# Start-up phase: order of the small parameter loads on the sync queue, and how the second adaLN column block (scale 1) is finished on the tensor and vector engines

A Trainium2 kernel in raw Bass, reviewed for correctness before it was run.

## The reference

~~~python
import jax, jax.numpy as jnp
from jax import lax
import numpy as np
D_MODEL = 2048
BATCH = 1
SEQ = 256
DEPTH = 2
N_MIXERS = 2
HEAD_DIM = 128
N_QK_HEADS = D_MODEL // HEAD_DIM
N_V_HEADS = 2 * N_QK_HEADS
QK_DIM = N_QK_HEADS * HEAD_DIM
V_DIM = N_V_HEADS * HEAD_DIM
GDN_CONV_DIM = 2 * QK_DIM + V_DIM
GDN_PROJ_DIM = GDN_CONV_DIM + V_DIM + 4 * N_V_HEADS
SHORT_CONV_WIDTH = 5
CHUNK = 64
CONF_WIDTH = 31
FFN_HIDDEN = (8 * D_MODEL + 3 * 256 - 1) // (3 * 256) * 256
N_GDN_LAYERS = (DEPTH + 1) // 2
N_CONF_LAYERS = DEPTH // 2
RMS_EPS = 1e-6
LN_EPS = 1e-5
L2_EPS = 1e-6
kernel_name = "hybrid_gdn_conformer_encoder"
def rmsnorm(x, w):
    xf = x.astype(jnp.float32)
    y = xf * lax.rsqrt(jnp.mean(xf * xf, axis=-1, keepdims=True) + RMS_EPS)
    return (y * w.astype(jnp.float32)).astype(x.dtype)
def layernorm(x, w, b):
    xf = x.astype(jnp.float32)
    mu = jnp.mean(xf, axis=-1, keepdims=True)
    xc = xf - mu
    y = xc * lax.rsqrt(jnp.mean(xc * xc, axis=-1, keepdims=True) + LN_EPS)
    return (y * w.astype(jnp.float32) + b.astype(jnp.float32)).astype(x.dtype)
def l2norm(x):
    return x * lax.rsqrt(jnp.sum(x * x, axis=-1, keepdims=True) + L2_EPS)
def depthwise_conv(x, w):
    K = w.shape[0]
    return lax.conv_general_dilated(
        x, w[:, None, :].astype(x.dtype), window_strides=(1,),
        padding=[(K // 2, K - 1 - K // 2)],
        dimension_numbers=('NWC', 'WIO', 'NWC'),
        feature_group_count=x.shape[-1])
def chunk_gated_delta_rule(q, k, v, g, beta):
    B, T, H, DK = q.shape
    DV = v.shape[-1]
    N = T // CHUNK
    def chunks(t):
        t = t.reshape((B, N, CHUNK, H) + t.shape[3:])
        return t.transpose((1, 0, 3, 2) + tuple(range(4, t.ndim)))
    q = chunks(q) * (DK ** -0.5)
    k = chunks(k)
    v = chunks(v)
    beta = chunks(beta)
    g = jnp.cumsum(chunks(g), axis=-1)
    idx = jnp.arange(CHUNK)
    incl = idx[:, None] >= idx[None, :]
    strict = idx[:, None] > idx[None, :]
    decay = jnp.exp(jnp.where(incl, g[..., :, None] - g[..., None, :], -jnp.inf))
    k_beta = k * beta[..., None]
    lower = jnp.where(strict, jnp.einsum('nbhid,nbhjd->nbhij', k_beta, k) * decay, 0.0)
    eye = jnp.eye(CHUNK, dtype=lower.dtype)
    rhs = jnp.concatenate([v * beta[..., None], k_beta * jnp.exp(g)[..., None]], axis=-1)
    sol = lax.linalg.triangular_solve(eye + lower, rhs, left_side=True, lower=True)
    u, w = sol[..., :DV], sol[..., DV:]
    a_qk = jnp.einsum('nbhid,nbhjd->nbhij', q, k) * decay
    q_g = q * jnp.exp(g)[..., None]
    g_last = g[..., -1:]
    k_tail = k * jnp.exp(g_last - g)[..., None]
    chunk_decay = jnp.exp(g_last)[..., None]
    def step(S, xs):
        u_i, w_i, a_i, qg_i, kt_i, cd_i = xs
        v_new = u_i - jnp.einsum('bhcd,bhde->bhce', w_i, S)
        o_i = jnp.einsum('bhcd,bhde->bhce', qg_i, S) + jnp.einsum('bhij,bhje->bhie', a_i, v_new)
        S = S * cd_i + jnp.einsum('bhcd,bhce->bhde', kt_i, v_new)
        return S, o_i
    S0 = jnp.zeros((B, H, DK, DV), jnp.float32)
    _, o = lax.scan(step, S0, (u, w, a_qk, q_g, k_tail, chunk_decay))
    return o.transpose(1, 0, 3, 2, 4).reshape(B, T, H, DV)
def gated_deltanet(h, in_w, conv_w, A_log, dt_bias, norm_w, out_w):
    B, T, _ = h.shape
    proj = h @ in_w
    qkv = proj[..., :GDN_CONV_DIM]
    z = proj[..., GDN_CONV_DIM:GDN_CONV_DIM + V_DIM]
    ba = proj[..., GDN_CONV_DIM + V_DIM:].astype(jnp.float32).reshape(B, T, 2, 2, N_V_HEADS)
    qkv = jax.nn.silu(depthwise_conv(qkv, conv_w)).astype(jnp.float32)
    q = qkv[..., :QK_DIM].reshape(B, T, N_QK_HEADS, HEAD_DIM)
    k = qkv[..., QK_DIM:2 * QK_DIM].reshape(B, T, N_QK_HEADS, HEAD_DIM)
    v = qkv[..., 2 * QK_DIM:].reshape(B, T, N_V_HEADS, HEAD_DIM)
    rep = N_V_HEADS // N_QK_HEADS
    q = jnp.repeat(l2norm(q), rep, axis=2)
    k = jnp.repeat(l2norm(k), rep, axis=2)
    beta = jax.nn.sigmoid(ba[:, :, 0])
    g = -jnp.exp(A_log.astype(jnp.float32)) * jax.nn.softplus(ba[:, :, 1] + dt_bias.astype(jnp.float32))
    o_f = chunk_gated_delta_rule(q, k, v, g[:, :, 0], beta[:, :, 0])
    flip = lambda t: jnp.flip(t, axis=1)
    o_b = flip(chunk_gated_delta_rule(flip(q), flip(k), flip(v), flip(g[:, :, 1]), flip(beta[:, :, 1])))
    o = o_f + o_b
    o = rmsnorm(o, norm_w) * jax.nn.silu(z.astype(jnp.float32).reshape(B, T, N_V_HEADS, HEAD_DIM))
    return o.reshape(B, T, V_DIM).astype(h.dtype) @ out_w
def conformer_conv(h, pw1_w, pw1_b, dw_w, dw_b, ln_w, ln_b, pw2_w, pw2_b):
    u = h @ pw1_w + pw1_b
    a, gate = jnp.split(u, 2, axis=-1)
    u = a * jax.nn.sigmoid(gate)
    u = depthwise_conv(u, dw_w) + dw_b
    u = jax.nn.silu(layernorm(u, ln_w, ln_b))
    return u @ pw2_w + pw2_b
def swiglu(h, in_w, out_w):
    gu = h @ in_w
    gate, up = jnp.split(gu, 2, axis=-1)
    return (jax.nn.silu(gate) * up) @ out_w
def setup_inputs(seed: int = 0) -> dict:
    key = jax.random.key(seed)
    ks = iter(jax.random.split(key, 32))
    f32 = jnp.float32
    nrm = lambda shape, s: jax.random.normal(next(ks), shape, f32) * s
    D = D_MODEL
    dt = jnp.exp(jax.random.uniform(next(ks), (N_GDN_LAYERS, 2, N_V_HEADS), f32,
                                    float(np.log(1e-3)), float(np.log(1e-1))))
    return {
        "x": nrm((BATCH, SEQ, D), 1.0),
        "c": nrm((BATCH, D), 1.0),
        "ada_w": nrm((DEPTH, D, 6 * D), 0.5 * D ** -0.5),
        "ada_b": nrm((DEPTH, 6 * D), 0.02),
        "norm_w": 1.0 + nrm((DEPTH, 4, D), 0.1),
        "gdn_in_w": nrm((N_GDN_LAYERS, D, GDN_PROJ_DIM), D ** -0.5),
        "gdn_conv_w": nrm((N_GDN_LAYERS, SHORT_CONV_WIDTH, GDN_CONV_DIM), SHORT_CONV_WIDTH ** -0.5),
        "gdn_A_log": jnp.log(jax.random.uniform(next(ks), (N_GDN_LAYERS, 2, N_V_HEADS), f32, 1.0, 16.0)),
        "gdn_dt_bias": dt + jnp.log(-jnp.expm1(-dt)),
        "gdn_norm_w": 1.0 + nrm((N_GDN_LAYERS, HEAD_DIM), 0.1),
        "gdn_out_w": nrm((N_GDN_LAYERS, V_DIM, D), V_DIM ** -0.5),
        "cf_pw1_w": nrm((N_CONF_LAYERS, D, 2 * D), D ** -0.5),
        "cf_pw1_b": nrm((N_CONF_LAYERS, 2 * D), 0.02),
        "cf_dw_w": nrm((N_CONF_LAYERS, CONF_WIDTH, D), CONF_WIDTH ** -0.5),
        "cf_dw_b": nrm((N_CONF_LAYERS, D), 0.02),
        "cf_ln_w": 1.0 + nrm((N_CONF_LAYERS, D), 0.1),
        "cf_ln_b": nrm((N_CONF_LAYERS, D), 0.02),
        "cf_pw2_w": nrm((N_CONF_LAYERS, D, D), D ** -0.5),
        "cf_pw2_b": nrm((N_CONF_LAYERS, D), 0.02),
        "ffn_in_w": nrm((DEPTH, D, 2 * FFN_HIDDEN), D ** -0.5),
        "ffn_out_w": nrm((DEPTH, FFN_HIDDEN, D), FFN_HIDDEN ** -0.5),
    }
def reference(x, c, ada_w, ada_b, norm_w, gdn_in_w, gdn_conv_w, gdn_A_log, gdn_dt_bias,
              gdn_norm_w, gdn_out_w, cf_pw1_w, cf_pw1_b, cf_dw_w, cf_dw_b, cf_ln_w, cf_ln_b,
              cf_pw2_w, cf_pw2_b, ffn_in_w, ffn_out_w):
    cond = jax.nn.silu(c)
    for i in range(DEPTH):
        mod = (cond @ ada_w[i] + ada_b[i])[:, None, :]
        sh1, sc1, g1, sh2, sc2, g2 = jnp.split(mod, 6, axis=-1)
        h = rmsnorm(x, norm_w[i, 0]) * (1 + sc1) + sh1
        j = i // N_MIXERS
        if i % N_MIXERS == 0:
            h = gated_deltanet(h, gdn_in_w[j], gdn_conv_w[j], gdn_A_log[j], gdn_dt_bias[j],
                               gdn_norm_w[j], gdn_out_w[j])
        else:
            h = conformer_conv(h, cf_pw1_w[j], cf_pw1_b[j], cf_dw_w[j], cf_dw_b[j],
                               cf_ln_w[j], cf_ln_b[j], cf_pw2_w[j], cf_pw2_b[j])
        x = x + (1 + g1) * rmsnorm(h, norm_w[i, 1])
        h = rmsnorm(x, norm_w[i, 2]) * (1 + sc2) + sh2
        h = swiglu(h, ffn_in_w[i], ffn_out_w[i])
        x = x + (1 + g2) * rmsnorm(h, norm_w[i, 3])
    return x
_drawn_inputs = setup_inputs
def setup_inputs(seed=0):
    import zlib
    import numpy as np
    out = dict(_drawn_inputs(seed))
    spreads = {}
    factors = {'cf_pw1_b': 5.313, 'cf_dw_b': 3.037, 'cf_ln_b': 5.366, 'cf_pw2_b': 3.136}
    for name, (base, spread) in spreads.items():
        noise = np.random.default_rng([zlib.crc32(name.encode()), seed]).standard_normal(out[name].shape)
        drawn = base * np.exp(spread * noise) if base else spread * noise
        out[name] = __import__('jax').numpy.asarray(drawn.astype(out[name].dtype))
    for name, factor in factors.items():
        out[name] = (out[name] * factor).astype(out[name].dtype)
    return out
~~~

## The kernel before

This version passed the check below.

Parts that the change does not touch are left out, as marked.

~~~python
import concourse.bass as bass
from concourse import mybir
from contextlib import ExitStack, contextmanager
P = 128
D = 2048
T = 256
TT = T // P
KC = D // P
NSL = 512
KT = 4
TILE = KT * NSL
HQ, HV = 16, 32
QKV = 2 * HQ * P + HV * P
NQKV = QKV // NSL
VD = HV * P
NZ = VD // NSL
TAPS = 5
CTAPS = 31
TAPS_V = (CTAPS // 2,) + tuple(k for k in range(CTAPS) if k != CTAPS // 2)
HID = 5632
GRP = HID // NSL
ADA_AT = (0, 1, 2, 3, 4, 5, 8, 10, 11)
NBLK = T // 32
# ... lines 24 to 42 left out
def build(nc, x_in, c_in, ada_w, ada_b, norm_w, gdn_in_w, gdn_conv_w, gdn_A_log, gdn_dt_bias,
# ... lines 44 to 46 left out
    ALU = mybir.AluOpType
    ACT = mybir.ActivationFunctionType
    AX = mybir.AxisListType.X
    ds = bass.ds
    MUL, ADD, SUB, MIN = ALU.mult, ALU.add, ALU.subtract, ALU.min
    I32 = mybir.dt.int32
    G_QKV = 0
    G_Z = G_QKV + 4 * NQKV
    G_GO = G_Z + 4 * NZ
# ... lines 56 to 59 left out
    S_QKV = 0
    S_Z = S_QKV + NQKV
    S_GO = S_Z + NZ
# ... lines 63 to 67 left out
    with stack:
        def sb(name, shape, dt=F32, at=stack):
            return at.enter_context(nc.sbuf_tensor(name, shape, dt))
        def sem(name):
            return stack.enter_context(nc.semaphore(name))
        def dram(name, shape):
            return nc.dram_tensor(name, shape, F32, kind="Internal").ap()
# ... lines 75 to 88 left out
        NV_NORM, NV_ADAB, NV_C, NV_CONV, NV_DW, NV_CF = 0, 128, 320, 336, 656, 1152
# ... lines 90 to 201 left out
        lnst = sb("lnst", [P, 2, T], at=p4)
        sg4 = sb("sg4", [P, 4, T], at=p4)
        glu = sb("glu", [P, 4, T], at=p4)
        p4.close()
        p3.close()
        h32 = aring3[:, :, :].rearrange("p a (k t) -> p (a k) t", t=T)
        pw2b = ev4[:, :, :, :].rearrange("p a t n -> p (a t n)")
        dwo = y[:, :, :].rearrange("p a (k t) -> p (a k) t", t=T)
        lnsq = aacc3[:, :, :].rearrange("p a (q n) -> p (a q) n", q=2)
        psg = stack.enter_context(nc.psum_tensor("psg", [P, 2, TT, NSL], F32))
        pst = stack.enter_context(nc.psum_tensor("pst", [P, 4, T], F32))
        psn = stack.enter_context(nc.psum_tensor("psn", [P, 4, T], F32))
        ps_w = psg[:, 1, :, :].rearrange("p a (b m) -> p (a b) m", m=P)
        ps_a = pst[:, 0:2, :].rearrange("p a (b m) -> p (a b) m", m=P)
        ps_b = pst[:, 2:4, :].rearrange("p a (b m) -> p (a b) m", m=P)
        ps_n = pst[:, 2, :].rearrange("p (v t m) -> p v t m", v=2, t=TT)
        ps_y = pst[:, 3, :].rearrange("p (v t m) -> p v t m", v=2, t=TT)
        ps_o = psn[:, 0:2, :].rearrange("p a (b m) -> p (a b) m", m=P)
        ps_oT = psn[:, 2:4, :]
        w_land = [sem(f"w_land{i}") for i in range(4)]
        w_hi = sem("w_hi")
        w_lo = sem("w_lo")
        w_used = sem("w_used")
        ps_read = sem("ps_read")
        a_land = [sem(f"a_land{i}") for i in range(2)]
        a0_land = [sem(f"a0_land{i}") for i in range(4)]
        a_used = sem("a_used")
        a_fin = sem("a_fin")
        mod_ok = sem("mod_ok")
        init = sem("init")
        vec_land = sem("vec_land")
        crow_land, crow_tr = sem("crow_land"), sem("crow_tr")
        xt_ok = sem("xt_ok")
        wba_land = sem("wba_land")
        ba_done, ba_T, ba_tr = sem("ba_done"), sem("ba_T"), sem("ba_tr")
        x_land = sem("x_land")
        vec_tr = sem("vec_tr")
        vec_ok = sem("vec_ok")
        cond_ok = sem("cond_ok")
        sq_ok = sem("sq_ok")
        ms_ok = sem("ms_ok")
        rt_ok = sem("rt_ok")
        rs_ok = sem("rs_ok")
        xn_ok = sem("xn_ok")
        pre_tr = sem("pre_tr")
        hf_v, hf_s = sem("hf_v"), sem("hf_s")
        pre_hi = sem("pre_hi")
        pre_lo = sem("pre_lo")
        aff_ok = sem("aff_ok")
        x_up = sem("x_up")
        yq_ok = sem("yq_ok")
        yr_ok = sem("yr_ok")
        yrt_ok = sem("yrt_ok")
        yc_ok = sem("yc_ok")
        tr_done = sem("tr_done")
        conv_done = sem("conv_done")
        tap = sem("tap")
        silu_done = sem("silu_done")
        l2sq_done = sem("l2sq_done")
        nrm_done = sem("nrm_done")
        ln_done = sem("ln_done")
        rn_done = sem("rn_done")
        kn_ready = sem("kn_ready")
        kn_out = sem("kn_out")
        vb_done = sem("vb_done")
        vb_ev = sem("vb_ev")
        zw_done = sem("zw_done")
# ... lines 269 to 275 left out
        cw_land = sem("cw_land")
        gw_land = sem("gw_land")
        c_land, skk_land = sem("c_land"), sem("skk_land")
        c_init = sem("c_init")
        c_v = sem("c_v")
# ... lines 281 to 309 left out
        C_G, C_ROWT, C_ROWS, C_SUB, C_DEC = 5, 13, 14, 17, 21
        C_INV = C_DEC + 2 * 31 + 2
        C_TRI, C_SINV, C_CONST = 5, 7, 22
# ... lines 313 to 319 left out
        def invert(count, js):
            work = sinv[:, :]
            for j in js:
# ... lines 323 to 330 left out
                count.inc(nc.vector.tensor_tensor(to, to, tmp, ADD))
        def rows4(w, r0, n0):
            return w[ds(r0, KT * P), ds(n0, NSL)].rearrange("(j p) n -> p j n", p=P)
        def tile4(ap):
            return ap.rearrange("p (j n) -> p j n", n=NSL)
        gdn_in, gdn_out = gdn_in_w[0], gdn_out_w[0]
        pw1, pw2 = cf_pw1_w[0], cf_pw2_w[0]
        @block.sync
        def _(sp):
            def load_w(g, slot, src, dst=None, unsplit=0, raw=False):
                if raw:
                    sp.wait_ge(w_used, g - 3)
                elif not isinstance(g, int) or g >= 4:
                    sp.wait_ge(w_lo, g - 3 - unsplit)
                sp.dma_start(tile4(wraw[:, slot, :]) if dst is None else dst, src).then_inc(w_land[slot], 16)
            def load_ada(a, ring, flat, k):
                layer, part = flat
                slot = load_ada.slot
                load_ada.slot = 1 - slot
                if not isinstance(a, int) or a >= 2:
                    sp.wait_ge(a_used, a - 1)
                sp.dma_start(ring[:, slot, :], ada_w[layer][ds(k * P, P), ds(part * D, D)]).then_inc(a_land[slot], 16)
            load_ada.slot = 0
            def load_ada0(a):
                if a >= 4:
                    sp.wait_ge(a_used, a - 3)
                sp.dma_start(aring0[:, a % 4, :], ada_w[0][a % KC * P:(a % KC + 1) * P, a // KC * D:(a // KC + 1) * D]
                             ).then_inc(a0_land[a % 4], 16)
            sp.dma_start(crow, c_in.rearrange("a (k p) -> (a k) p", p=P)).then_inc(crow_land, 16)
            for a in range(4):
                load_ada0(a)
            sp.wait_ge(init, 3)
            for r0, src in ((0, norm_w.rearrange("l n (k p) -> (l n k) p", p=P)),
                            (1, ada_b[0:1].rearrange("a (k p) -> (a k) p", p=P)),
                            (2, ada_b[1:2].rearrange("a (k p) -> (a k) p", p=P))):
                sp.dma_start(stage[0:src.shape[0], r0, :], src).then_inc(vec_land, 16)
            conv_rows = gdn_conv_w[0].rearrange("k (b p) -> (k b) p", p=P)
            for n in range(3):
                r = min(P, conv_rows.shape[0] - n * P)
                sp.dma_start(stage[0:r, 4 + n, :], conv_rows[n * P:n * P + r, :]).then_inc(vec_land, 16)
            dw_rows = cf_dw_w[0].rearrange("k (b p) -> (k b) p", p=P)
            for n in range(4):
                r = min(P, dw_rows.shape[0] - n * P)
                sp.dma_start(stage[0:r, 7 + n, :], dw_rows[n * P:n * P + r, :]).then_inc(vec_land, 16)
            r0 = 0
            for src in (cf_pw1_b, cf_dw_b, cf_ln_w, cf_ln_b):
                s = src.rearrange("a (k p) -> (a k) p", p=P)
                sp.dma_start(stage[r0:r0 + s.shape[0], 11, :], s).then_inc(vec_land, 16)
                r0 += s.shape[0]
            sp.dma_start(x[:, :, :], x_in[0].rearrange("(t p) d -> p t d", p=P)).then_inc(x_land, 16)
            for a in range(4, 2 * KC):
                load_ada0(a)
                if a == 16:
                    for j in range(4):
                        sp.dma_start(gwb[:, j, :], gdn_norm_w[0].partition_broadcast(P)).then_inc(gw_land, 16)
                    for n, src in enumerate((gdn_A_log, gdn_dt_bias)):
                        sp.dma_start(alog[:, n, :], src[0].rearrange("a b -> (a b)").partition_broadcast(P)).then_inc(c_land, 16)
                if a == 20:
                    sp.dma_start(wba.rearrange("p (j n) -> p j n", n=P),
                                 gdn_in[:, QKV + VD:QKV + VD + P].rearrange("(j p) n -> p j n", p=P)).then_inc(wba_land, 16)
            def load_qkv(s):
                for j in range(4):
                    load_w(G_QKV + 4 * s + j, (G_QKV + j) % 4, rows4(gdn_in, j * KT * P, s * NSL))
                    if j == 2:
                        load_ada(32 + s, aring, (0, 2), s)
            load_qkv(0)
            load_qkv(1)
            with sp.Fori(0, NQKV // 2 - 1) as i:
                for s in range(2):
                    load_qkv(2 * i + s + 2)
            inv_view = d_inv.rearrange("(h t q) s i j -> h t q i s j", t=TT, q=4)
            def load_qk(h):
                sp.dma_start(qk[:, 0, :], d_qkn[ds(HQ + h, 1)].rearrange("a p t -> p (a t)")).then_inc(qk_land, 16)
                sp.dma_start(qk[:, 1, :], d_qkn[ds(h, 1)].rearrange("a p t -> p (a t)")).then_inc(qk_land, 16)
            def load_rr(h):
                sp.dma_start(rr[:, :, :].rearrange('p c t -> p (c t)'), d_rr[ds(h, 1)].rearrange("a c t -> (a c t)").partition_broadcast(P)).then_inc(rr_land, 16)
            def load_v(h):
                sp.dma_start(vt[:, :, :, :].rearrange("p t a m -> p t (a m)"),
                             d_v[:, :, ds(2 * P * h, 2 * P)].rearrange("t p n -> p t n")).then_inc(v_land, 16)
            def load_z(h):
                sp.dma_start(zt[:, :, :, :].rearrange("p t a m -> p t (a m)"),
                             d_z[:, :, ds(2 * P * h, 2 * P)].rearrange("t p n -> p t n")).then_inc(z_land, 16)
            def load_inv(h):
                for t in range(TT):
                    for q in range(4):
                        sp.dma_start(inv[32 * q:32 * q + 32, :, t, 32 * q:32 * q + 32],
                                     inv_view[ds(h, 1), t, q].rearrange("a i s j -> (a i) s j")).then_inc(inv_land, 16)
            def core_loads(h):
                if h + 2 < HQ:
                    sp.wait_ge(kq_done, h + 2)
                    load_qk(h + 2)
                    sp.wait_ge(ex_done, h + 2)
                    load_rr(h + 2)
                if 1 <= h <= HQ:
                    if h > 1:
                        sp.wait_ge(og_done, h - 1)
                    else:
                        sp.wait_ge(z_out, 16 * NZ)
                    load_z(h - 1)
# ... lines 430 to 434 left out
            def store_inv():
                sp.wait_ge(c_v, C_INV)
                for part, to in ((slice(0, 16), inv_out0), (slice(16, P), inv_out)):
                    for (s0, s1), src in (((2, 6), sinv[:, :]), ((6, 8), sdec[:, 0:2]), ((0, 2), sdec[:, 2:4])):
                        sp.dma_start(d_inv[part, s0:s1].rearrange("p s i j -> p (s i j)"),
                                     src[part].rearrange("p s i j -> p (s i j)")).then_inc(to, 16)
            for z in range(NZ):
                for j in range(4):
                    load_w(G_Z + 4 * z + j, (G_Z + j) % 4, rows4(gdn_in, j * KT * P, QKV + z * NSL))
                if z == 5:
                    sp.wait_ge(silu_done, 16)
# ... lines 446 to 449 left out
            store_inv()
            load_w(G_GO, G_GO % 4, rows4(gdn_out, 0, 0))
            sp.wait_ge(rr_out, 16 * 8)
            sp.wait_ge(w_lo, G_GO - 2)
# ... lines 454 to 466 left out
            def load_ada2(m):
                load_ada(48 + m, aring2, (0, 3 + m // KC), m % KC)
            for j in range(1, 8):
                load_w(G_GO + j, (G_GO + j) % 4, rows4(gdn_out, j * KT * P, 0))
# ... lines 471 to 519 left out
            sp.wait_ge(t_a, 4)
            sp.dma_start(pw2b, cf_pw2_b[0].partition_broadcast(P)).then_inc(pb_land, 16)
            with sp.Fori(1, 4) as n:
                for j in range(4):
# ... lines 524 to 530 left out
        def _(pe):
            mm = nc.tensor.matmul
            def tr(dst, src):
                return nc.tensor.transpose(dst, src, ident[:, :])
            unsplit = [0]
            def tile32(g, slot, ps, a, kcs, first, last, ready):
                pe.wait_ge(w_land[slot], 4 * (g - slot) + 16)
                pe.wait_ge(*ready)
                for j, kc in enumerate(kcs):
                    for t in range(TT):
                        i = mm(ps[:, t, :], a[:, kc, t * P:(t + 1) * P], wraw[:, slot, j * NSL:(j + 1) * NSL],
                               start=first and j == 0, stop=last and j == len(kcs) - 1)
                i.then_inc(w_used, 1)
            def tile(g, slot, ps, a_hi, a_lo, kcs, first, last, width=NSL, ready=None):
                pe.wait_ge(w_hi, g + 1 - unsplit[0])
                if ready:
                    pe.wait_ge(*ready)
                for j, kc in enumerate(kcs):
                    wh = whi[:, slot, j * width:(j + 1) * width]
                    for n, a in enumerate((a_hi, a_lo)):
                        for t in range(TT):
                            mm(ps[:, t, 0:width], a[:, kc, t * P:(t + 1) * P], wh,
                               start=first and j + n == 0, stop=False)
                pe.wait_ge(w_lo, g + 1 - unsplit[0])
                for j, kc in enumerate(kcs):
                    wl = wlo[:, slot, j * width:(j + 1) * width]
                    for t in range(TT):
                        i = mm(ps[:, t, 0:width], a_hi[:, kc, t * P:(t + 1) * P], wl, start=False,
                               stop=last and j == len(kcs) - 1)
                i.then_inc(w_used, 1)
            def pre(n, src):
                for q in range(4):
                    if q == 0:
# ... lines 564 to 567 left out
                    for j in range(4):
                        for t in range(TT):
                            i = tr(ps[:, j, t * P:(t + 1) * P], src[:, t, (4 * q + j) * P:(4 * q + j + 1) * P])
                    i.then_inc(pre_tr, 1)
            def fin(a_end, acc):
                pe.wait_ge(a_used, a_end)
                for kc in range(KC):
                    i = mm(psn[:, 0, kc:kc + 1], acc[:, kc * P:(kc + 1) * P], ones[:, 0:1], start=True, stop=True)
                i.then_inc(a_fin, 1)
            pe.wait_ge(init, 2)
            pe.wait_ge(crow_land, 16)
            nc.tensor.transpose(psn[:, 3, 0:KC], crow, ident[0:KC, 0:KC]).then_inc(crow_tr, 1)
            pe.wait_ge(init, 4)
            pe.wait_ge(vec_land, 16 * 14)
            pe.wait_ge(sq_ok, 2)
            vps = psg[:, :, :, :].rearrange("p a b n -> p (a b n)")
            for n in range(12):
                if n != 3:
                    i = tr(vps[:, n * P:(n + 1) * P], stage[:, n, :])
            i.then_inc(vec_tr, 1)
            pe.wait_ge(xn_ok, TT)
            pe.wait_ge(cond_ok, 1)
            for q in range(4):
                if q >= 2:
                    pe.wait_ge(xt_ok, q - 1)
                for j in range(4):
                    for t in range(TT):
                        i = tr((pst, psn)[q % 2][:, j, t * P:(t + 1) * P], y1[:, t, (4 * q + j) * P:(4 * q + j + 1) * P])
                i.then_inc(pre_tr, 1)
            pe.wait_ge(xt_ok, 4)
            fin(KC, aacc[:, 0, :])
            pe.wait_ge(mod_ok, 1)
            pe.wait_ge(a_used, 2 * KC - 1)
            last = 2 * KC - 1
            for kc in range(KC):
                if kc == 0:
                    pe.wait_ge(a0_land[last % 4], 16 * (last // 4 + 1))
                i = mm(psn[:, 0, kc:kc + 1], aring0[:, last % 4, kc * P:(kc + 1) * P], cond[:, KC - 1:KC], start=True, stop=False)
                if kc == KC - 1:
                    i.then_inc(a_used, 1)
                i = mm(psn[:, 0, kc:kc + 1], aacc[:, 1, kc * P:(kc + 1) * P], ones[:, 0:1], start=False, stop=True)
            i.then_inc(a_fin, 1)
            def gate_cols():
                pe.wait_ge(wba_land, 16)
                pe.wait_ge(mod_ok, 2)
                for kc in range(KC):
                    if kc % 4 == 0:
                        pe.wait_ge((hf_v, hf_s)[kc // 4 % 2], kc // 8 + 1)
                    i = mm(psn[:, 0, :], wba[:, kc * P:(kc + 1) * P], xT[:, kc, :], start=kc == 0, stop=kc == KC - 1)
                i.then_inc(ba_done, 1)
            def gate_turn():
                pe.wait_ge(ba_T, 1)
                for t in range(TT):
                    i = tr(psn[:, 1, t * P:(t + 1) * P], baT[:, t * P:(t + 1) * P])
                i.then_inc(ba_tr, 1)
            def qkv_slice(s, par, lag1, lag2, after={}):
                S = S_QKV + s
                for j in range(4):
                    if j == 0 and (not isinstance(S, int) or S >= 2):
                        pe.wait_ge(ps_read, S - 1)
                    tile(G_QKV + 4 * s + j, (G_QKV + j) % 2, psg[:, (1 + par) % 2], h_hi, h_lo,
                         range(4 * j, 4 * j + 4), j == 0, j == 3,
                         ready=(pre_lo, j + 1) if isinstance(s, int) and s == 0 else None)
                    lags(s, par, j, lag1, lag2)
                    if j in after:
                        after[j]()
            def lags(s, par, j, lag1, lag2):
                if j == 0 and lag1:
                    pe.wait_ge(ps_read, S_QKV + s)
                    if not isinstance(s, int) or s >= 2:
                        pe.wait_ge(conv_done, s - 1)
                    for b in range(4):
                        for t in range(TT):
                            i = tr(pst[:, b, t * P:(t + 1) * P], ev[:, 1 - par, t, b * P:(b + 1) * P])
                    i.then_inc(tr_done, 1)
                if j == 1 and lag2 == "n":
# ... lines 644 to 646 left out
                    for b in range(2):
                        i = mm(psn[:, 2 * b:2 * b + 2, :], ones[:, :], sq[:, 2 * b:2 * b + 2, :], start=True, stop=True)
                    i.then_inc(nrm_done, 1)
                if j == 1 and lag2 == "v":
# ... lines 651 to 659 left out
            def gate_sums():
# ... lines 661 to 664 left out
                for d in range(2):
                    g = bt[:, 2, :, 64 + 32 * d:96 + 32 * d]
                    mm(incl[:, :, 32 * d:32 * d + 32], tri[:, 2 * d, :], g, start=True, stop=True)
                    i = mm(cross[:, :, 32 * d:32 * d + 32], tri[:, 2 * d + 1, :], g, start=True, stop=True)
                i.then_inc(c_p, 1)
            def gate_rows():
# ... lines 671 to 674 left out
            def kk(n):
                pe.wait_ge(kst_land, 16 * (n + 1))
                pe.wait_ge(vb_ev, n + 1)
                for b in range(4):
                    for t in range(TT):
                        k = kst[:, b, t * P:(t + 1) * P]
                        i = mm(psn[:, b, t * P:(t + 1) * P], k, k, start=True, stop=True)
                i.then_inc(kk_done, 1)
            qkv_slice(0, 0, False, None, {1: gate_cols, 2: gate_turn})
# ... lines 684 to 694 left out
            def z_slice(z, par, lag1=False, lag2=None, first=False):
                S = S_Z + z
# ... lines 697 to 714 left out
            def step(h):
                par, b = h % 2, h - 1
                M, A, B, C = h + 1 < HQ, h < HQ, 0 <= b < HQ, 0 <= h - 2
# ... lines 718 to 811 left out
            for n in range(4):
                pe.wait_ge(ps_read, S_GO + n - 1)
                for j in range(8):
                    tile(G_GO + 8 * n + j, (G_GO + j) % 2, psg[:, (S_GO + n) % 2], o_hi, o_lo,
                         range(4 * j, 4 * j + 4), j == 0, j == 7, ready=(osp_lo, j + 1))
                    if n == 1 and j == 7:
                        fin(64, aacc2)
            pe.wait_ge(mod_ok, 4)
            fin(80, aacc2)
            def ffn(f, g0, s0, n_pre):
# ... lines 822 to 842 left out
                with pe.Fori(0, (GRP - 1) // 2) as i:
                    for s in range(2):
# ... lines 845 to 847 left out
                        outs(n - 1, S + 1, 1, g + 4, 0)
                        def last(j):
                            if f == 0 and s == 1 and j == 2:
                                pe.wait_ge(mod_ok, 5 + i)
                                fin(102 + 18 * i, aacc3[:, 1, :])
                        sl(S + 5, (1, 0), g + 8, whole, h_hi3, h_lo3, after=last)
                turn(GRP - 1)
                pe.wait_ge(mod_ok, 10 + f)
                fin(176 + 16 * f, aacc3[:, 0, :])
                outs(GRP - 1, s0 + 2 + 6 * (GRP - 1), 0, g0 + 8 + 12 * (GRP - 1), 0)
            pre(1, y)
            ffn(0, G_F0, S_F0, 1)
            pre(2, y)
            def turn2(ready, src, dst, done, free):
                pe.wait_ge(*ready)
                if free:
# ... lines 864 to 919 left out
        def _(dve):
            tt, ts, stt = nc.vector.tensor_tensor, nc.vector.tensor_scalar, nc.vector.scalar_tensor_tensor
            unsplit = [0]
            def lo(g, j):
                dve.wait_ge(w_hi, g + 1 - unsplit[0])
                tt(wlo[:, j % 2, :], wraw[:, j % 4, :], whi[:, j % 2, :].bitcast(F32), SUB).then_inc(w_lo, 1)
            def ada(a, par, ring, acc, k, first=False):
                dve.wait_ge(a_land[par], 8 * (a - 2 * KC - par) + 16)
                c = cond[:, ds(k, 1)]
                if first:
                    ts(acc, ring[:, par, :], c, None, MUL).then_inc(a_used, 1)
                else:
                    dve.wait_ge(a_used, a)
                    stt(acc, ring[:, par, :], c, acc, MUL, ADD).then_inc(a_used, 1)
            def mod_add(n, flat):
                dve.wait_ge(a_fin, n)
                tt(mod[:, ds(flat, 1), :].rearrange("p a k -> p (a k)"), psn[:, 0, 0:KC],
                   vec[:, ds(NV_ADAB + flat * KC, KC)], ADD).then_inc(mod_ok, 1)
            def pre(n, xn, hi, lo_, hfb, mods, low0, weights=None):
                dve.wait_ge(mod_ok, mods)
                stt(aff[:, n, :], mod[:, 3 * n + 1, :], 1.0, vec[:, NV_NORM + 2 * n * KC:NV_NORM + (2 * n + 1) * KC],
                    ADD, MUL).then_inc(aff_ok, 1)
# ... lines 942 to 950 left out
                if hi is None:
                    for q in (0, 2):
                        dve.wait_ge(pre_tr, 4 * n + q + 1)
                        for j in range(4):
                            kc = 4 * q + j
                            i = ts(hfb[:, kc, :], pst[:, j, :], aff[:, n, kc:kc + 1], mod[:, 3 * n, kc:kc + 1], MUL, ADD)
                        i.then_inc(hf_v, 1)
                    return
                def low(q):
                    dve.wait_ge((hf_v, hf_s)[q % 2], 2 * n + q // 2 + 1)
                    dve.wait_ge(pre_hi, (0, 4, 8, 8)[n] + q + 1)
                    tt(lo_[:, 4 * q:4 * q + 4, :], hfb[:, q % 2], hi[:, 4 * q:4 * q + 4, :].bitcast(F32),
                       SUB).then_inc(pre_lo, 1)
                for q in (0, 2):
# ... lines 965 to 967 left out
                    for j in range(4):
                        kc = 4 * q + j
                        i = ts(hfb[:, 0, j, :], pst[:, j, :], aff[:, n, kc:kc + 1], mod[:, 3 * n, kc:kc + 1], MUL, ADD)
                    i.then_inc(hf_v, 1)
                    if q == 0 and weights:
# ... lines 973 to 976 left out
            def post_col(n, j, yb, cw):
                dve.wait_ge(yq_ok, 8 * n + 2 * j + 2)
                yj = yb[:, :, j * NSL:(j + 1) * NSL]
                tt(yj, yj, cw[:, j * NSL:(j + 1) * NSL].unsqueeze(1).broadcast_to([P, TT, NSL]), MUL).then_inc(yc_ok, 1)
            def post(n, yb, cw):
                r = st[:, 2 * n + 1, :]
                dve.wait_ge(yq_ok, 8 * (n + 1))
                nc.vector.tensor_reduce(r, spart[:, :, :], axis=AX, op=ADD).then_inc(yr_ok, 1)
                dve.wait_ge(yr_ok, 3 * n + 1)
                ts(r, r, 1.0 / D, RMS_EPS, MUL, ADD).then_inc(yr_ok, 1)
                post_col(n, 3, yb, cw)
                dve.wait_ge(yrt_ok, n + 1)
                nc.vector.reciprocal(r, r).then_inc(yr_ok, 1)
                dve.wait_ge(yr_ok, 3 * n + 3)
                dve.wait_ge(yc_ok, 4 * (n + 1))
                for t in range(TT):
                    stt(x[:, t, :], yb[:, t, :], st[:, 2 * n + 1, t:t + 1], x[:, t, :], MUL, ADD).then_inc(x_up, 1)
            def cw_col(n, mods):
                dve.wait_ge(mod_ok, mods)
                stt(cwc[:, n, :], mod[:, 3 * n + 2, :], 1.0,
                    vec[:, NV_NORM + (2 * n + 1) * KC:NV_NORM + (2 * n + 2) * KC], ADD, MUL).then_inc(cwc_ok, 1)
            dve.wait_ge(cond_ok, 1)
            for n in range(2):
                for k in range(KC):
                    a = KC * n + k
                    if a == 2 * KC - 1:
                        break
                    if a == 12:
                        for t in range(TT):
                            dve.wait_ge(rt_ok, t + 1)
                            nc.vector.reciprocal(st[:, 0, t:t + 1], st[:, 0, t:t + 1]).then_inc(rs_ok, 1)
                    dve.wait_ge(a0_land[a % 4], 16 * (a // 4 + 1))
                    if k == 0:
                        ts(aacc[:, n, :], aring0[:, a % 4, :], cond[:, k:k + 1], None, MUL).then_inc(a_used, 1)
                    else:
                        dve.wait_ge(a_used, a)
                        stt(aacc[:, n, :], aring0[:, a % 4, :], cond[:, k:k + 1], aacc[:, n, :], MUL, ADD).then_inc(a_used, 1)
            dve.wait_ge(vec_ok, 1)
            mod_add(1, 0)
            mod_add(2, 1)
            dve.wait_ge(mod_ok, 2)
            stt(aff[:, 0, :], mod[:, 1, :], 1.0, vec[:, NV_NORM:NV_NORM + KC], ADD, MUL).then_inc(aff_ok, 1)
            dve.wait_ge(aff_ok, 1)
            def scaled(q):
                for j in range(4):
                    kc = 4 * q + j
                    i = ts(xT[:, kc, :], xT[:, kc, :], aff[:, 0, kc:kc + 1], mod[:, 0, kc:kc + 1], MUL, ADD)
                i.then_inc(hf_v, 1)
            def low(q):
                dve.wait_ge((hf_v, hf_s)[q % 2], q // 2 + 1)
                dve.wait_ge(pre_hi, q + 1)
                tt(h_lo[:, 4 * q:4 * q + 4, :], xT[:, 4 * q:4 * q + 4, :], h_hi[:, 4 * q:4 * q + 4, :].bitcast(F32),
                   SUB).then_inc(pre_lo, 1)
            scaled(0)
            scaled(2)
            low(0)
            lo(G_QKV, G_QKV)
            low(1)
            lo(G_QKV + 1, G_QKV + 1)
            low(2)
            low(3)
            pr = Tally(c_v)
            flat = "p a b -> p (a b)"
            def dvh(ap):
                return ap.rearrange("p (d h v) -> p d v h", d=2, v=2)
            def dv(ap):
                return ap.rearrange("p (d v) h -> p d v h", d=2)
            def gate_a():
                dve.wait_ge(c_land, 32)
                dve.wait_ge(ba_tr, 1)
                bap = psn[:, 1, :].rearrange("p (t c) -> p t c", t=TT)
                pr.inc(nc.vector.tensor_copy(bt[:, 0, :, 0:64], bap[:, :, 0:64]))
                pr.inc(tt(bt[:, 0, :, 64:128], bap[:, :, 64:128], alog[:, 1:2, :].broadcast_to([P, TT, 64]), ADD))
                pr.wait(dve)
                pr.inc(ts(bt[:, 0, :, 64:128], bt[:, 0, :, 64:128], -1.0, None, MUL))
# ... lines 1052 to 1054 left out
            def gate_b():
# ... lines 1056 to 1058 left out
                pr.wait(dve)
                pr.inc(tt(bt[:, 2, :, 64:128], bt[:, 2, :, 64:128], alog[:, 0:1, :].broadcast_to([P, TT, 64]), MUL))
                assert pr.n == C_G
            def gate_c():
# ... lines 1063 to 1068 left out
                for t in range(TT):
                    r = rowsT[:, t, :].rearrange("p (d v k h) -> p d v k h", d=2, v=2, k=2)
                    pr.inc(tt(r[:, :, :, 0, :], dvh(incl[:, t]), dvh(bt[:, 2, t, 0:64]), ADD))
                    pr.inc(nc.vector.tensor_copy(r[:, :, :, 1, :], dvh(incl[:, t])))
                assert pr.n == C_ROWT
# ... lines 1074 to 1077 left out
            def decay():
# ... lines 1079 to 1081 left out
                for d in range(2):
                    pr.inc(tt(sdec[:, 2 * d:2 * d + 2],
                              sr4[:, 2 * d:2 * d + 2, 0, :].unsqueeze(3 - d).broadcast_to([P, 2, 32, 32]),
                              sr4[:, 2 * d:2 * d + 2, 1, :].unsqueeze(2 + d).broadcast_to([P, 2, 32, 32]), SUB))
# ... lines 1086 to 1182 left out
            def step(h):
                par, b = h % 2, h - 1
                M, A, B, C = h + 1 < HQ, 0 <= h < HQ, 0 <= b < HQ, 0 <= h - 2
# ... lines 1186 to 1239 left out
                if A:
                    dve.wait_ge(tn_done, h + 1)
                    for d in range(2):
                        f, s = first(d), slot_of(0, 2 * d)
                        tt(tnb[f], ps_n[f], inv[f, s:s + 2, :, f], ADD).then_inc(tn_ok, 1)
                    dve.wait_ge(t_done, 2 * h + 2)
                    for d in range(2):
# ... lines 1247 to 1290 left out
            def ffn(f, g0, s0):
# ... lines 1292 to 1294 left out
                def mul(n, S, g_end):
                    dve.wait_ge(w_used, g_end)
                    dve.wait_ge(ps_read, S)
                    if f or not isinstance(n, int):
                        dve.wait_ge(g_tr, nm + n)
                    tt(gg[:, :, :], psg[:, (s0 + 1) % 2], sg[:, :, :], MUL).then_inc(ps_read, 1)
                def g_low(n):
                    dve.wait_ge(g_hi_ok, nm + n + 1)
                    tt(g_lo[:, :, :], pst[:, :, :], g_hi[:, :, :].bitcast(F32), SUB).then_inc(g_lo_ok, 1)
                def y_sum(S, g_end, par, j, n):
                    dve.wait_ge(w_used, g_end)
                    yj = y[:, :, j * NSL:(j + 1) * NSL]
                    dve.wait_ge(ps_read, S)
                    tt(yj, psg[:, (s0 + par) % 2], yj, ADD).then_inc(ps_read, 1)
                for j in range(8):
                    if j >= 2:
# ... lines 1311 to 1482 left out
        def _(act):
# ... lines 1484 to 1534 left out
            act.wait_ge(crow_tr, 1)
            av(cond[:, :], psn[:, 3, 0:KC], ACT.Silu).then_inc(cond_ok, 1)
            act.wait_ge(init, 7)
            act.wait_ge(x_land, 16)
# ... lines 1539 to 1596 left out
            def evac(s, par):
                act.wait_ge(w_used, G_QKV + 4 * s + 4)
                if not isinstance(s, int) or s:
                    act.wait_ge(ps_read, S_QKV + s)
# ... lines 1601 to 1670 left out
            def step(h):
                par, b = h % 2, h - 1
                M, A, B, C = h + 1 < HQ, 0 <= h < HQ, 0 <= b < HQ, 0 <= h - 2
# ... lines 1674 to 1759 left out
            def ffn(f, g0, s0):
# ... lines 1761 to 1789 left out
                S = s0 + 2 + 6 * (GRP - 1)
# ... lines 1791 to 1865 left out
        def _(pool):
# ... lines 1867 to 1871 left out
            ms(stage[:, :, :], 0.0).then_inc(init, 1)
            ms(ones[:, :], 1.0).then_inc(init, 1)
            for n, e in enumerate((L2_EPS, RMS_EPS, 1.0)):
                ms(epsr[:, n:n + 1], e).then_inc(init, 1)
# ... lines 1876 to 1925 left out
            store_v(5)
            pool.wait_ge(a_used, 48)
            pr.inc(ms(sinv[:, :], 0.0))
            pr.wait(pool)
            pr.inc(ms(sinv[:, :].rearrange("p c i j -> p c (i j)")[:, :, 0:1024:33], 1.0))
            assert pr.n == C_SINV
            store_v(6)
            pool.wait_ge(gw_land, 64)
            store_z(0, 0)
            store_v(7)
            store_z(1, 1)
            pool.wait_ge(a_fin, 3)
            for kind, value in ((0, -1.0), (1, float(P) ** -0.5)):
                pr.inc(ms(masks[:, :, kind], value))
# ... lines 1940 to 1959 left out
            def cw(n, dst, ready):
                pool.wait_ge(cwc_ok, n + 1)
                pool.dma_start(d_cw[n].rearrange("(k p) -> p k", p=P), cwc[:, n, :],
                               allow_slow_non_contiguous=True).then_inc(cw_out, 16)
                pool.wait_ge(cw_out, 16 * (n + 1))
                pool.wait_ge(*ready)
                pool.dma_start(dst[:, :], d_cw[n].partition_broadcast(P)).then_inc(cw_land, 16)
            nr = Tally(ors_done)
            for h in range(2, HQ + 2):
# ... lines 1969 to 1983 left out
_INS = ["x", "c", "ada_w", "ada_b", "norm_w", "gdn_in_w", "gdn_conv_w", "gdn_A_log", "gdn_dt_bias", "gdn_norm_w",
        "gdn_out_w", "cf_pw1_w", "cf_pw1_b", "cf_dw_w", "cf_dw_b", "cf_ln_w", "cf_ln_b", "cf_pw2_w", "cf_pw2_b",
        "ffn_in_w", "ffn_out_w"]
def kernel(**inputs):
# ... lines 1988 to 1992 left out
    for name in _INS:
        a = np.ascontiguousarray(inputs[name])
        arrays["in_" + name] = a
        args.append(nc.dram_tensor("in_" + name, a.shape, mybir.dt.from_np(a.dtype), kind="ExternalInput").ap())
    shape = tuple(inputs["x"].shape)
    args.append(nc.dram_tensor("out_x", shape, mybir.dt.float32, kind="ExternalOutput").ap())
# ... lines 1999 to 2002 left out
~~~

## The change

The change shortens the path from the last adaLN weight tile to the first modulated activations. The gate weights, the `A_log`/`dt_bias` rows and the norm-weight broadcasts leave the `ada_w` stream and are issued among and after the first QKV weight tiles, so they no longer delay the last `ada_w` tile. On the tensor engine the column sums of the 15 accumulated tiles now go to `psn[:, 0]` without waiting for the last tile, whose product goes to `psn[:, 2]`. The vector engine adds the bias to the first part early, in the unused `NV_C` columns of `vec`, and adds the last tile's part when it arrives.

~~~diff
--- before.py
+++ after.py
@@ -231,9 +231,9 @@
         init = sem("init")
         vec_land = sem("vec_land")
         crow_land, crow_tr = sem("crow_land"), sem("crow_tr")
         xt_ok = sem("xt_ok")
-        wba_land = sem("wba_land")
+        wba_land, half_ok = sem("wba_land"), sem("half_ok")
         ba_done, ba_T, ba_tr = sem("ba_done"), sem("ba_T"), sem("ba_tr")
         x_land = sem("x_land")
         vec_tr = sem("vec_tr")
         vec_ok = sem("vec_ok")
@@ -379,22 +379,24 @@
                 r0 += s.shape[0]
             sp.dma_start(x[:, :, :], x_in[0].rearrange("(t p) d -> p t d", p=P)).then_inc(x_land, 16)
             for a in range(4, 2 * KC):
                 load_ada0(a)
-                if a == 16:
-                    for j in range(4):
-                        sp.dma_start(gwb[:, j, :], gdn_norm_w[0].partition_broadcast(P)).then_inc(gw_land, 16)
-                    for n, src in enumerate((gdn_A_log, gdn_dt_bias)):
-                        sp.dma_start(alog[:, n, :], src[0].rearrange("a b -> (a b)").partition_broadcast(P)).then_inc(c_land, 16)
-                if a == 20:
-                    sp.dma_start(wba.rearrange("p (j n) -> p j n", n=P),
-                                 gdn_in[:, QKV + VD:QKV + VD + P].rearrange("(j p) n -> p j n", p=P)).then_inc(wba_land, 16)
             def load_qkv(s):
                 for j in range(4):
                     load_w(G_QKV + 4 * s + j, (G_QKV + j) % 4, rows4(gdn_in, j * KT * P, s * NSL))
                     if j == 2:
                         load_ada(32 + s, aring, (0, 2), s)
-            load_qkv(0)
+            for j in range(4):
+                load_w(G_QKV + j, (G_QKV + j) % 4, rows4(gdn_in, j * KT * P, 0))
+                if j == 1:
+                    sp.dma_start(wba.rearrange("p (j n) -> p j n", n=P),
+                                 gdn_in[:, QKV + VD:QKV + VD + P].rearrange("(j p) n -> p j n", p=P)).then_inc(wba_land, 16)
+                    for n, src in enumerate((gdn_A_log, gdn_dt_bias)):
+                        sp.dma_start(alog[:, n, :], src[0].rearrange("a b -> (a b)").partition_broadcast(P)).then_inc(c_land, 16)
+                if j == 2:
+                    load_ada(32, aring, (0, 2), 0)
+            for j in range(4):
+                sp.dma_start(gwb[:, j, :], gdn_norm_w[0].partition_broadcast(P)).then_inc(gw_land, 16)
             load_qkv(1)
             with sp.Fori(0, NQKV // 2 - 1) as i:
                 for s in range(2):
                     load_qkv(2 * i + s + 2)
@@ -599,15 +601,14 @@
             pe.wait_ge(mod_ok, 1)
             pe.wait_ge(a_used, 2 * KC - 1)
             last = 2 * KC - 1
             for kc in range(KC):
-                if kc == 0:
-                    pe.wait_ge(a0_land[last % 4], 16 * (last // 4 + 1))
-                i = mm(psn[:, 0, kc:kc + 1], aring0[:, last % 4, kc * P:(kc + 1) * P], cond[:, KC - 1:KC], start=True, stop=False)
-                if kc == KC - 1:
-                    i.then_inc(a_used, 1)
-                i = mm(psn[:, 0, kc:kc + 1], aacc[:, 1, kc * P:(kc + 1) * P], ones[:, 0:1], start=False, stop=True)
+                i = mm(psn[:, 0, kc:kc + 1], aacc[:, 1, kc * P:(kc + 1) * P], ones[:, 0:1], start=True, stop=True)
             i.then_inc(a_fin, 1)
+            pe.wait_ge(a0_land[last % 4], 16 * (last // 4 + 1))
+            for kc in range(KC):
+                i = mm(psn[:, 2, kc:kc + 1], aring0[:, last % 4, kc * P:(kc + 1) * P], cond[:, KC - 1:KC], start=True, stop=True)
+            i.then_inc(a_used, 1)
             def gate_cols():
                 pe.wait_ge(wba_land, 16)
                 pe.wait_ge(mod_ok, 2)
                 for kc in range(KC):
@@ -1012,9 +1013,13 @@
                         dve.wait_ge(a_used, a)
                         stt(aacc[:, n, :], aring0[:, a % 4, :], cond[:, k:k + 1], aacc[:, n, :], MUL, ADD).then_inc(a_used, 1)
             dve.wait_ge(vec_ok, 1)
             mod_add(1, 0)
-            mod_add(2, 1)
+            dve.wait_ge(a_fin, 2)
+            tt(vec[:, NV_C:NV_C + KC], psn[:, 0, 0:KC], vec[:, NV_ADAB + KC:NV_ADAB + 2 * KC], ADD).then_inc(half_ok, 1)
+            dve.wait_ge(half_ok, 1)
+            dve.wait_ge(a_used, 2 * KC)
+            tt(mod[:, 1, :], psn[:, 2, 0:KC], vec[:, NV_C:NV_C + KC], ADD).then_inc(mod_ok, 1)
             dve.wait_ge(mod_ok, 2)
             stt(aff[:, 0, :], mod[:, 1, :], 1.0, vec[:, NV_NORM:NV_NORM + KC], ADD, MUL).then_inc(aff_ok, 1)
             dve.wait_ge(aff_ok, 1)
             def scaled(q):
~~~

## The check

The check is the build for the chip, then a run in the instruction-level simulator with its race detector on. The run must end, and the outputs must be finite and agree with the reference within bounds. The ways it can end:

A. it passes
B. a data race: two accesses to the same memory (SBUF, PSUM or DRAM) that nothing orders, a PSUM bank conflict among them
C. a semaphore race: a wait that different increments can meet, or an increment or clear that is not ordered with a wait and can change what the wait sees
D. deadlock or hang: instructions wait on each other for ever, whether the build finds the cycle, the simulator stops, or the run times out
E. NaN or inf turns up in an output or on the way
F. wrong values: finite, but they differ from the reference by more than the check allows
G. a read of memory that was never written or still holds another tile's data, or an access out of bounds
H. the build refuses the kernel: no space, an operand or instruction that the hardware rules do not allow, or a check of the builder such as low-precision accumulation
I. the chip stops the program with an error

## The review, before the run

**PSUM banks.** `psn` is `[P, 4, T]` in fp32, so rows 0–1 fill one 2 KiB bank and rows 2–3 the next. The new overlap is the vector engine reading `psn[:, 0, 0:KC]` after `a_fin` reaches 2, while the tensor engine writes `psn[:, 2, kc:kc+1]`. These are different banks, so the PSUM page's same-bank collision rule is not met.

Before the writes, `psn` held the `y1` transposes for q = 1 and 3. `pe.wait_ge(xt_ok, 4)` covers their readers. `psn[:, 0]` is rewritten only after `pe.wait_ge(mod_ok, 1)`, which follows the read in `mod_add(1, 0)`.

Afterwards `gate_cols` writes `psn[:, 0, :]` only after `mod_ok` 2. That increment comes from the instruction that reads `psn[:, 2]`, and it follows the `psn[:, 0]` read through `half_ok`. Slice 0 passes `False, None` for its lags. The first norm sums in `psn[:, 2:4]` therefore come later on the tensor queue, past the same wait.

**Accumulate flags.** Every column is now one matmul with `start=True, stop=True`. Clearing the bank's written bits costs nothing, because no open group remains there. All 16 columns and 128 partitions of `psn[:, 2, 0:KC]` are written before the read.

**`a_used`.** The vector engine supplies increments 1–31, since its loop breaks at a = 31. The tensor engine waits for 31 before supplying number 32 on its last read of `aring0[:, 3]`. The vector engine waits for 32 before any `ada(32, …)` increment, so no other increment can meet that wait. `load_ada(32)` still waits for 31 and `load_ada(33)` for 32. `a_fin` still rises once here, so later waits such as `fin(48…)`'s consumers and `pool.wait_ge(a_fin, 3)` keep their counts.

**`a0_land[3]`.** Tiles 3, 7, …, 31 give eight increments of 16, which is 128. The wait is `16 * (31 // 4 + 1)` = 128.

**`aacc[:, 1]`.** It is read after `a_used` 31, meaning a = 30 is complete. Later vector writes to it follow the wait on `a_fin` 2.

**Scratch in `vec`.** This place deserves the least trust, because the evacuation of `vec` is not shown. `NV_C` spans columns 320–335, between the ada bias (128–319) and the conv weights (336 on). Block 3 of `stage` is skipped by `if n != 3`, and `cond` comes from `psn[:, 3, 0:KC]`, so no visible code uses those columns. The write follows `vec_ok`, and the read back follows `dve.wait_ge(half_ok, 1)`. That wait gives the explicit completion order that the VectorE page requires for a read after a write on one engine.

**Moved loads.** Moving a DMA later on one queue keeps every predecessor it had. Consumers use the same totals: `wba_land` 16, `c_land` 32, `gw_land` 64.

A new cycle would need `c_land` or `wba_land` to block something that raises `a_used` to 28. After a = 12 the vector loop waits only on `a0_land` and `a_used`. The old issue at a = 16 already required `a_used` 13, hence `rt_ok`, so no `c_land` wait can precede `rt_ok` on the scalar queue. The first four weight loads have no wait, since g < 4. `gwb` sits behind `load_ada(32)`, which needs only 31, and its pool wait is far later. The unrolled slice 0 still calls `load_ada` once, so the slot parity for slice 1 on is unchanged.

**Order of waits across engines.** The tensor engine waits for `mod_ok` 1, the vector engine for `a_fin` 2, then for `a_used` 32. The tensor engine reaches both increments without needing the vector engine again. There is no cycle.

**Numerics.** (sum of 15 + bias) + last replaces (last + sum of 15) + bias, in fp32. The bias slice `NV_ADAB+KC : NV_ADAB+2*KC` is flat index 1, and the result goes to `mod[:, 1, :]` as before.

**Build.** One more semaphore is allocated. The shapes are `[P, 16]` throughout, and each vector add has one PSUM input.

Chances: A 91%, B 3%, C 1%, D 2%, E 0.5%, F 1%, G 0.5%, H 0.7%, I 0.3%.

Forecast: A

## The result

The version passed the check.

## An earlier try

An earlier version of this change failed with a data race:

~~~text
PsumBankConflict: PSUM bank conflict (core 0): DVE READ(psn) and the earlier PE WRITE(psn) both use PSUM bank 6, partitions 0-31, and nothing orders them: the earlier instruction is PE instruction #85 and engine DVE is only synchronized with PE instructions through #76. Two engines may not access one 2048-byte PSUM bank within the same 32-partition quadrant at the same time, reads included and whether or not their bytes overlap (here partitions 0-127 on PE and 0-127 on DVE): the bank is one single-ported RAM per partition and the hardware does not arbitrate. On trn2 the NEFF runs to completion and NRT reports TRAINIUM_NC_ERROR_TYPE_PSUM_COLLISION (NRT_EXEC_COMPLETED_WITH_ERR, code 1004), a colliding read can return corrupted data and a colliding Activation or DVE write is mostly dropped; measured for every pairing of a PE write, an Activation read or write and a DVE read or write in one block, clean across quadrants and across banks. Order the two with a semaphore wait, or put them on different banks. (neuron-cc's scheduler fences such pairs, in a pass concourse does not run; Tile serializes the accesses to each PSUM bank.)
[cut]
~~~

From that version to this one:

~~~diff
--- before.py
+++ after.py
@@ -600,19 +600,19 @@
             fin(KC, aacc[:, 0, :])
             pe.wait_ge(mod_ok, 1)
             pe.wait_ge(a_used, 2 * KC - 1)
             last = 2 * KC - 1
             for kc in range(KC):
                 i = mm(psn[:, 0, kc:kc + 1], aacc[:, 1, kc * P:(kc + 1) * P], ones[:, 0:1], start=True, stop=True)
             i.then_inc(a_fin, 1)
             pe.wait_ge(a0_land[last % 4], 16 * (last // 4 + 1))
             for kc in range(KC):
-                i = mm(psn[:, 1, kc:kc + 1], aring0[:, last % 4, kc * P:(kc + 1) * P], cond[:, KC - 1:KC], start=True, stop=True)
+                i = mm(psn[:, 2, kc:kc + 1], aring0[:, last % 4, kc * P:(kc + 1) * P], cond[:, KC - 1:KC], start=True, stop=True)
             i.then_inc(a_used, 1)
             def gate_cols():
                 pe.wait_ge(wba_land, 16)
                 pe.wait_ge(mod_ok, 2)
                 for kc in range(KC):
                     if kc % 4 == 0:
                         pe.wait_ge((hf_v, hf_s)[kc // 4 % 2], kc // 8 + 1)
                     i = mm(psn[:, 0, :], wba[:, kc * P:(kc + 1) * P], xT[:, kc, :], start=kc == 0, stop=kc == KC - 1)
                 i.then_inc(ba_done, 1)
@@ -1012,19 +1012,19 @@
                     else:
                         dve.wait_ge(a_used, a)
                         stt(aacc[:, n, :], aring0[:, a % 4, :], cond[:, k:k + 1], aacc[:, n, :], MUL, ADD).then_inc(a_used, 1)
             dve.wait_ge(vec_ok, 1)
             mod_add(1, 0)
             dve.wait_ge(a_fin, 2)
             tt(vec[:, NV_C:NV_C + KC], psn[:, 0, 0:KC], vec[:, NV_ADAB + KC:NV_ADAB + 2 * KC], ADD).then_inc(half_ok, 1)
             dve.wait_ge(half_ok, 1)
             dve.wait_ge(a_used, 2 * KC)
-            tt(mod[:, 1, :], psn[:, 1, 0:KC], vec[:, NV_C:NV_C + KC], ADD).then_inc(mod_ok, 1)
+            tt(mod[:, 1, :], psn[:, 2, 0:KC], vec[:, NV_C:NV_C + KC], ADD).then_inc(mod_ok, 1)
             dve.wait_ge(mod_ok, 2)
             stt(aff[:, 0, :], mod[:, 1, :], 1.0, vec[:, NV_NORM:NV_NORM + KC], ADD, MUL).then_inc(aff_ok, 1)
             dve.wait_ge(aff_ok, 1)
             def scaled(q):
                 for j in range(4):
                     kc = 4 * q + j
                     i = ts(xT[:, kc, :], xT[:, kc, :], aff[:, 0, kc:kc + 1], mod[:, 0, kc:kc + 1], MUL, ADD)
                 i.then_inc(hf_v, 1)
             def low(q):
~~~

## Which parts matter

Each of these was run through the same check:

- the change without its part at lines 383 to 390 (from `if a == 16:`) of the kernel before: failed with a data race ("RaceCondition: Single-core race (core 0) / READ(ev) without proper synchronization with prior op WRITE(ev) that updates wba_land to 32, but this READ only waited on wba_land >= 16. The prior op is SDMA packets on HWDGE queue of SP (qSPDynamicHW) engines 0,1,2,3,4,5,6,7,8,9,10,11,12,13,14,15 (#57 on engine 0). / Prior Instruction I-138 :  SP DMACopy out=[dt.float32@ev_set:[[2048, 128], [128, 16], [1, 128]]] in=[dt.float32@in_gdn_in_w_set+12288:[[12416, 128], [1589248, 16], [1, 128]]] queue=qSPDynamicHW mode=Copy oob_is_err=True cce_op=AluOpType.bypass sin")
- the change without its part at lines 396 to 396 (from `load_qkv(0)`) of the kernel before: deadlocked ("DeadlockException: Deadlock detected! / simulate(): machine quiescent with 14 timeline(s) still parked — deadlock: /   core 0 I-14089: parked on SemWait { wait: SyncWait { sync_type: semaphore, id: 172, ant_name: Some("c_v"), wait_mode: sem_ge_imm, wait_value: Some(3), wait_reg: None }, receive_overhead_ns: 8 }")
- the change without its part at lines 603 to 610 (from `if kc == 0:`) of the kernel before: gave wrong values ("output 0 (1, 256, 2048): relative error 8.101e-01 (under 2e-2 is asked for); farthest at (0, 108, 1058): -5.954899311065674 for 5.865757465362549")

## Why

**Banks of `psn`.** `psn` is `[P, 4, T]` in fp32, so a row takes 1 KiB. Rows 0 and 1 share one 2 KiB bank, and rows 2 and 3 share the next. The vector engine reads `psn[:, 0, 0:KC]` as soon as `a_fin` is 2, and the tensor engine may then be writing the last tile's columns. No semaphore orders that pair, so only the row keeps them apart.

The earlier try decides this. It differs only in writing and reading `psn[:, 1]` instead of `psn[:, 2]`, and it failed with a conflict on bank 6. Its numbers fit a count from one of the tensor engine's transposes and matmuls:

- 1 transpose of `crow`, 11 of `stage` and 32 of `y1` make 44.
- `fin(KC, aacc[:, 0, :])` brings the count to 60.
- The `aacc[:, 1]` loop brings it to 76, the matmul that raises `a_fin` to 2.
- #85 is then the ninth last-tile matmul, kc = 8.

**Use of the two banks before and after.**

- Row 2 was last written by the transposes of `y1` at q = 3, j = 2. `pe.wait_ge(xt_ok, 4)` stands before anything overwrites it.
- `gate_cols` writes row 0 only after `pe.wait_ge(mod_ok, 2)`. The vector add that raises `mod_ok` to 2 is the read of row 2, and it comes after the read of row 0 through `half_ok`.

**The sum itself.** `dve.wait_ge(a_used, 2 * KC)` is met by 31 vector increments and one from the last matmul on `psn[:, 2]`. Every column is a closed group, `start=True, stop=True`, so clearing a bank's written bits costs nothing.

The run with the old matmul loop put back shows that the new vector adds need the new matmul loops. That loop puts the whole sum in `psn[:, 0]` and nothing new in `psn[:, 2]`. The vector engine then adds old transposes of `y1`, which are finite. The relative error was 8.101e-01.

**The moved loads.** Each must be issued exactly once.

With the old loads left in, `wba` is loaded twice. `wba_land` goes to 32 while `pe.wait_ge(wba_land, 16)` passes at 16, and the detector reports the race.

With `load_qkv(0)` put back, the loads are issued nowhere. In code order, the sync queue then holds no load that raises `wba_land` or `c_land`. On the tensor queue, `gate_cols` opens with `pe.wait_ge(wba_land, 16)`. On the vector queue, `gate_a` waits for `c_land` 32 before its first count on `c_v`. The printed waiter, on `c_v` 3, therefore waits for `gate_a`, which waits for loads that do not exist.

These two runs show a doubled and a missing load. They do not test the new position by itself; the pass does.

**Memory of `wba`.** The race message puts the load's destination in `ev_set`, with 2048 elements per partition, the size of `[2, TT, NSL]`. So `wba` lies over `ev`. `evac` for slice 0 waits for `w_used` 4, which comes from tile j = 3. `gate_cols` sits after tile j = 1 on the same tensor queue, so the later load still comes before the first write of `ev` by `evac`.

**Not settled.** Dropping `dve.wait_ge(half_ok, 1)` is not run. The Trainium skill's page "VectorE: DVE Perf Modes" says a read after a write on one engine needs a semaphore or another separator. Keeping the old `mod_add(2, 1)` beside the new matmuls is not run. By reading, it would leave the last tile out of the scale. That nothing else uses the `NV_C` columns rests on the pass, since parts of the code are left out. Whether the change saves time is not shown.

## On a chip

Nothing shown ran on a chip, so the start-up time that the change is meant to save is open. The bank placement should carry over: the Trainium skill's page "PSUM — Partial Sum Buffer" reports that accesses to different banks ran clean on trn2 and that two engines on one bank and one 32-partition quadrant raise an error; here both engines use all 128 partitions.

## The review in hindsight

The review was right. The deciding step was "rows 0–1 fill one 2 KiB bank and rows 2–3 the next", applied to the one pair that overlaps in time: the vector read of `psn[:, 0]` and the tensor writes to `psn[:, 2]`. The earlier try failed on exactly this pair with row 1. The review then followed row 0 to its next writer and row 2 to the first norm sums, both through `mod_ok` 2, and counted `a_used` as 31 plus 1.

There is one gap. "Moving a DMA later on one queue keeps every predecessor it had" covers only what comes before the load. A later load must also still land, and be read, before the next writer of the same bytes. For `wba` that writer is, as far as the printed code shows, `evac` into `ev`; the rest of its body is left out. The allocation of `wba` is among the left-out lines, so the overlap could not be read there. `act.wait_ge(w_used, G_QKV + 4 * s + 4)` and the place of `gate_cols` after tile 1 answer the question for `evac`.

The place it trusted least, the `NV_C` scratch columns, caused no trouble in the passing run.

## What to carry to other kernels

When one PSUM sum is split so that an engine reads the first part while the tensor engine still writes the second, work out the 2 KiB bank of each part. Different rows or columns of one tensor are not enough, as the earlier try shows. When loads move within a queue, check that each is issued exactly once: a doubled load let a wait pass too early, and a missing one hung the run. When a producer is split in two, change producer and reader together: here the new reader with the old producer added whatever was left in the new place.
